# A change to a kernel

A Trainium2 kernel in raw Bass. Each change is traced through the code before it is run; then its result is given, and at the end why.

## The inputs

From the reference program:

~~~python
D_MODEL = 1024
BATCH = 1
SEQ = 512
DEPTH = 1
MEM_LEN = 256
MIX_WIDTH = D_MODEL
HGRN_WIDTH = MIX_WIDTH // 2
MLSTM_WIDTH = MIX_WIDTH - HGRN_WIDTH
HGRN_HEADS = 4
HGRN_HEAD_DIM = HGRN_WIDTH // HGRN_HEADS
MLSTM_HEADS = 4
MLSTM_HEAD_DIM = MLSTM_WIDTH // MLSTM_HEADS
CONV_WIDTH = 5
XATTN_HEADS = 4
XATTN_HEAD_DIM = D_MODEL // XATTN_HEADS
D_FF = 4 * D_MODEL
CHUNK = 64
NORM_EPS = 1e-6
MLSTM_FGATE_BIAS = 3.0
IN_SPLITS = (HGRN_WIDTH, HGRN_WIDTH, HGRN_WIDTH, HGRN_WIDTH, HGRN_WIDTH,
             MLSTM_WIDTH, MLSTM_WIDTH, MLSTM_WIDTH, MLSTM_WIDTH,
             MLSTM_HEADS, MLSTM_HEADS, MLSTM_HEADS, MLSTM_HEADS)
D_IN = 5 * HGRN_WIDTH + 4 * MLSTM_WIDTH + 4 * MLSTM_HEADS
ATT_HEADS = 8
ATT_KV_HEADS = 2
ATT_HEAD_DIM = 64
ATT_GROUP = ATT_HEADS // ATT_KV_HEADS
ATT_Q_DIM = ATT_HEADS * ATT_HEAD_DIM
ATT_KV_DIM = ATT_KV_HEADS * ATT_HEAD_DIM
WINDOW = 128
ATT_BLOCK = 128
ROPE_DIM = ATT_HEAD_DIM // 4
ROPE_THETA = 500000.0
GLA_HEADS = 4
EPS = 1e-6
def setup_inputs(seed=0):
    out = dict(first_inputs(seed))
    for name, value in second_inputs(seed + 1).items():
        if name != "x":
            out[name + "_2"] = value
    return out
def setup_inputs(seed=0):
    import zlib
    import numpy as np
    out = dict(_drawn_inputs(seed))
    spreads = {}
    factors = {'norm_xattn': 7.923,
     'norm_mem': 4.104,
     'mlstm_conv_b': 5.558,
     'attn_sink_2': 57.519,
     'norm_ple_2': 3.007}
    for name, (base, spread) in spreads.items():
        noise = np.random.default_rng([zlib.crc32(name.encode()), seed]).standard_normal(out[name].shape)
        drawn = base * np.exp(spread * noise) if base else spread * noise
        out[name] = __import__('jax').numpy.asarray(drawn.astype(out[name].dtype))
    for name, factor in factors.items():
        out[name] = (out[name] * factor).astype(out[name].dtype)
    return out
~~~

## The kernel

This version passes the check below. Parts that the changes do not touch are left out, as marked.

~~~python
from contextlib import ExitStack
from itertools import chain
import numpy as np
import concourse.bass as bass
from concourse import mybir
ALU = mybir.AluOpType
ACT = mybir.ActivationFunctionType
F32 = mybir.dt.float32
F32R = mybir.dt.float32r
I32 = mybir.dt.int32
AX = mybir.AxisListType
P = 128
S = 512
D = 1024
ST = S // P
KT = D // P
MEM = 256
MT_ = MEM // P
EPS = 1e-6
C = 128
CW = C + 1
H = 4
# ... lines 23 to 28 left out
PANEL = 4096
# ... lines 30 to 46 left out
BASE, BANK, USE = {}, [], []
_uses = [0] * 8
for _name, _count, *_where in STAGES:
    BASE[_name] = len(BANK)
# ... lines 51 to 59 left out
def build(nc, ctx, A, out):
    def sb(name, shape, dt=F32):
        return ctx.enter_context(nc.sbuf_tensor(name, shape, dt))
    x_keep = nc.dram_tensor("x_keep", (S, D), F32, kind="Internal").ap()
    def sem(name):
        return ctx.enter_context(nc.semaphore(name))
# ... lines 66 to 68 left out
    X = sb("X", [P, ST, D])
# ... lines 70 to 72 left out
    XTS = shared_r[:, 0:2 * PANEL].rearrange("p (b k s) -> p b k s", b=2, k=KT)
    XT = shared[:, 0:PANEL].rearrange("p (k s) -> p k s", k=KT)
    ident = sb("ident", [P, P])
# ... lines 76 to 82 left out
    PT = sb("PT", [P, 2, P])
    bc = sb("bc", [P, 2048])
    small = sb("small", [P, 256])
    banks = [ctx.enter_context(nc.psum_tensor(f"bank{i}", [P, S], F32)) for i in range(8)]
    class Area:
        def __init__(self, at=0, of=None):
            self.at, self.of = at, arena if of is None else of
        def take(self, *dims):
            n = int(np.prod(dims))
            a = self.of[:, self.at:self.at + n]
            self.at += n
            assert self.at <= ARENA, self.at
            if len(dims) == 1:
                return a
            names = "abcdef"[:len(dims)]
            return a.rearrange(f"p ({' '.join(names)}) -> p {' '.join(names)}", **dict(zip(names, dims)))
# ... lines 99 to 104 left out
    def S_(name):
        if name not in sems:
            sems[name] = sem(name)
        return sems[name]
    def bank_claim(pe, n):
        if USE[n]:
            pe.wait_ge(bank_free[BANK[n]], USE[n])
        return banks[BANK[n]]
    def bank_ready(ins, n):
        ins.then_inc(bank_full[BANK[n]], 1)
    def bank_written(eng, n):
        eng.wait_ge(bank_full[BANK[n]], USE[n] + 1)
    def bank_take(eng, n):
        bank_written(eng, n)
        return banks[BANK[n]]
    def bank_release(ins, n):
        ins.then_inc(bank_free[BANK[n]], 1)
    def bank_done(eng, n):
        eng.wait_ge(bank_free[BANK[n]], USE[n] + 1)
    def release_own(eng, ins, n):
        bank_release(ins, n)
        bank_done(eng, n)
    class Chain:
        def __init__(self, eng, name):
            self.eng, self.sem, self.n = eng, sem(name), 0
# ... lines 130 to 135 left out
    class Stages:
        def __init__(self, eng):
            self.eng, self.n = eng, 0
            met.append(self)
# ... lines 140 to 144 left out
    PB = {}
    own_signals = split_count = 0
    part_used = sem("part_used")
    def add(w, c0, n, base, groups=4, k0=0, kt=KT, closes=True, split=True):
        nonlocal own_signals, split_count
        count = min(4, kt)
        kp = kt // count
        first = len(parts)
        for q in range(count):
            last = closes and q == count - 1
# ... lines 155 to 162 left out
    def stage(name, w, cols, base=None, **kw):
        PB[name] = len(panels)
# ... lines 165 to 178 left out
    for half in range(2):
# ... lines 180 to 231 left out
    def par(name, i):
        which, c = COL[name]
        return PT[:, which, c + i:c + i + 1]
# ... lines 235 to 239 left out
    sm_a, sm_b, sm_c, sm_d = (small[:, 112 + 16 * i:128 + 16 * i] for i in range(4))
    pos_i = small[:, 180:184].bitcast(I32)
    invf = small[:, 184:192]
# ... lines 243 to 266 left out
    CIN = X.rearrange("p j (a s) -> p (j a) s", s=S)
# ... lines 268 to 277 left out
    NEAR = b.take(ST, 2, P)
    OFF = [b.take(3 * P) for _ in range(2)]
    b.take(2 * P)
    memx_at = b.at
    MEMX = b.take(MT_, D)
    sel = bc[0:64, 0:1024].rearrange("p (r x) -> p r x", x=P)
    SQM = Area(mixer_top + KT * S).take(MT_, D)
# ... lines 285 to 291 stand in the diff
        for j in range(n):
            last = act.activation(XS[:, j, :], src[:, j, :], ACT.Square, accum_out=ss[:, j:j + 1])
        last.then_inc(S_("norm_sq"), 1)
        act.wait_ge(S_("norm_ms"), nth(tag))
        act.activation(sd[:, 0:n], ms[:, 0:n], ACT.Sqrt).then_inc(S_("norm_sd"), 1)
        for d in range(KT):
            if whole:
                bank = bank_take(act, base + d)
                bank_release(act.activation(dst[:, d, :], bank[:, 0:n * P], ACT.Copy, scale=par(gain, d)), base + d)
            else:
                evac_hi(act, base + d, dst[:, 0, d, :], par(gain, d), n * P)
    def norm_dve(dve, link, tag, src, n, gain, dst, base, whole=False):
        dve.wait_ge(S_("norm_sq"), nth(tag))
        dve.tensor_scalar(ms[:, 0:n], ss[:, 0:n], 1.0 / D, EPS, ALU.mult, ALU.add).then_inc(S_("norm_ms"), 1)
        dve.wait_ge(S_("norm_sd"), nth(tag))
        link(dve.reciprocal(rstd[:, 0:n], sd[:, 0:n]))
        for j in range(n):
            last = dve.tensor_scalar(XS[:, j, :], src[:, j, :], rstd[:, j:j + 1], None, ALU.mult)
        last.then_inc(S_("norm_xs"), 1)
# ... lines 311 to 316 stand in the diff
    def turn_pe(pe, src, n, base):
        for d in range(KT):
            bank = bank_claim(pe, base + d)
# ... lines 320 to 329 stand in the diff
            if part["split"]:
                pe.wait_ge(S_("w_split"), part["split"])
                halves = [h.rearrange("p (k n) -> p k n", k=part["kp"]) for h in split_slot(p)]
                pairs = ((0, 0), (0, 1), (1, 0))
            else:
# ... lines 335 to 340 stand in the diff
                bank = bank_claim(pe, n) if opens else banks[BANK[n]]
                for kk in range(part["kp"]):
                    k = part["k0"] + kk
                    for a, b in pairs:
                        if fm:
                            W_, x_ = halves[a][:, kk, g * P:(g + 1) * P], x[b][:, k, 0:toks]
                            dst = bank[:, 0:toks]
                        else:
                            j, c0 = g % ST, g // ST * 512
                            x_, W_ = halves[a][:, kk, c0:c0 + cn], x[b][:, k, j * P:(j + 1) * P]
                            dst = bank[:, 0:cn]
                        first = opens and kk == 0 and (a, b) == (0, 0)
                        final = part["bank"] is not None and kk == part["kp"] - 1 and (a, b) == pairs[-1]
                        ins = pe.matmul(dst, W_, x_, start=first, stop=final)
                if part["bank"] is not None:
                    bank_ready(ins, n)
                elif g == panel["groups"] - 1:
                    ins.then_inc(part_used, 1)
                yield
    both_of = lambda t, *at: [t[:, b][at] if at else t[:, b] for b in range(2)]
    XB = [XTS[:, b] for b in range(2)]
    split_turn = [0]
    def split_parts_of(pool, link, name, count=None, skip=0, takes_over=False):
# ... lines 364 to 375 left out
    def split_hi(act, name, at, upto):
        todo = [p for w in range(PB[name], next_stage(name)) for p in panels[w]["parts"]]
        for p in todo[at[0]:upto]:
            act.wait_ge(raw_full[p % 4], 16 * (p // 4 + 1))
            part_done(act, split_parts[parts[p]["split"] - 3])
            act.activation(split_slot(p)[0], raw(p), ACT.Copy).then_inc(S_("w_hi"), 1)
# ... lines 382 to 401 left out
        for _ in range(count):
# ... lines 403 to 410 left out
    def evac_hi(act, n, dst, gain=1.0, toks=S):
        bank = bank_take(act, n)
        act.activation(dst, bank[:, 0:toks], ACT.Copy, scale=gain).then_inc(S_("x_hi"), 1)
        turned["act"] += 1
    def evac_lo(dve, n, dst, hi, gain=1.0, toks=S):
        turned["dve"] += 1
        dve.wait_ge(S_("x_hi"), turned["dve"])
        bank_release(dve.scalar_tensor_tensor(dst, banks[BANK[n]][:, 0:toks], gain, hi.bitcast(F32), ALU.mult, ALU.subtract), n)
    def add_dve(dve, base):
        for i in range(2):
            for j in range(ST):
                n = base + i * ST + j
                bank = bank_take(dve, n)
                xs = X[:, j, i * 512:(i + 1) * 512]
                bank_release(dve.tensor_tensor(xs, bank[:, :], xs, ALU.add), n)
    hg_order = [("own", 0, 0)]
    for m in range(2 * ST + 1):
        last = m % ST == ST - 1
# ... lines 429 to 464 left out
    def hg_pe(pe, steps):
        run_steps(steps, hg_first)
        for what, m, x in hg_order:
# ... lines 468 to 484 left out
            elif what == "out":
# ... lines 486 to 489 left out
                for h in range(H):
                    dst = bank[:, h * C:(h + 1) * C]
# ... lines 492 to 507 left out
    def hg_act(act):
        hi, done = [2], [0]
        def keys_of(m):
# ... lines 511 to 513 left out
            act.activation(HK, NLK[:, d, :, c * C:(c + 1) * C], ACT.Exp, scale=-1.0).then_inc(S_("h_k"), 1)
# ... lines 515 to 519 left out
        for m in range(2 * ST):
            d, i, c = chunk_of(m)
            cv = hg_view(CH, d, c)
            for l, b in enumerate(LEVELS):
# ... lines 524 to 528 left out
                act.activation(k, k, ACT.Exp, scale=-1.0 if d == 0 else 1.0).then_inc(S_("h_e"), 1)
# ... lines 530 to 673 left out
    cell_out = lambda h, t: BASE["mlstm"] + 2 * ST * h + ST + t
# ... lines 675 to 679 left out
        for _ in steps:
# ... lines 681 to 741 left out
    def conv_silu(act, part):
        for at, i in enumerate(CONV[part]):
            n = BASE["conv%d" % part] + at
            act.wait_ge(S_("conv_y"), 4 * part + at + 1)
# ... lines 746 to 748 left out
    def conv_taps(dve, link, part):
        for j in (0, 1, 3, 4):
            lo, hi = max(0, 2 - j), min(S, S + 2 - j)
            for at, i in enumerate(CONV[part]):
                n = BASE["conv%d" % part] + at
                bank = bank_take(dve, n)
                last = dve.scalar_tensor_tensor(bank[:, lo:hi], CIN[:, i, lo + j - 2:hi + j - 2], par("conv_w", 8 * j + i), bank[:, lo:hi], ALU.mult, ALU.add)
            link(last)
        dve.sem_inc(S_("conv_y"), 4)
    def head_squares(act, h):
        bank_done(act, cell_out(h, ST - 1))
        for c in range(ST):
            ins = act.activation(COUT[:, h, c * C:(c + 1) * C], MIX[:, c, 512 + h * C:512 + (h + 1) * C], ACT.Square,
                                 accum_out=head_ss[:, 2 * H * c + H + h:2 * H * c + H + h + 1])
        return ins
    def mix_act(act, link, hi):
# ... lines 765 to 781 left out
        act.activation(heads_of(head_ss, 0), heads_of(head_ss, 0), ACT.Sqrt).then_inc(S_("sd_a"), 1)
        link(act.activation(FT[0:64, :], FG[0:64, :], ACT.Abs))
        link(act.activation(FT[0:64, :], FT[0:64, :], ACT.Exp, scale=-1.0))
        act.activation(FT[0:64, :], FT[0:64, :], ACT.Ln, bias=1.0).then_inc(S_("ln_m"), 1)
# ... lines 786 to 791 left out
        act.activation(RE[0:64, :], RE[0:64, :], ACT.Exp, scale=-1.0).then_inc(S_("rows"), 1)
        for i, (dst, n) in enumerate(((ATM, BASE["gates"]), (ETM, BASE["gates"] + 1))):
# ... lines 794 to 807 left out
        act.dma_start(X[:, :, :], A["x"].rearrange("a (j p) d -> p (a j) d", p=P)).then_inc(S_("x_again"), 16)
        keys_evacuate(act, 1)
        for h in range(H):
            act.wait_ge(S_("near"), h + 1)
            act.activation(NEAR, NEAR, ACT.Exp)
            for s in range(ST):
# ... lines 814 to 816 left out
                for d in range(2):
                    cols, part = off_cols(s, d)
# ... lines 819 to 833 left out
        act.activation(heads_of(head_ss, 1), heads_of(head_ss, 1), ACT.Sqrt).then_inc(S_("sd_b"), 1)
# ... lines 835 to 849 left out
    def mix_dve(dve, link):
# ... lines 851 to 855 left out
        dve.tensor_scalar(heads_of(head_ss, 0), heads_of(head_ss, 0), 1.0 / P, EPS, ALU.mult, ALU.add).then_inc(S_("ms_a"), 1)
# ... lines 857 to 860 left out
        for j in range(MT_):
            last = dve.tensor_scalar(MEMX[:, j, :], MEMX[:, j, :], rstd[:, j:j + 1], None, ALU.mult)
        last.then_inc(S_("mem_xs"), 1)
# ... lines 864 to 894 left out
        def weigh(h, s):
            kb = bank_take(dve, score(h, s))
            dve.wait_ge(S_("dexp"), h * ST + s + 1)
            for d in range(2):
                cols, part = off_cols(s, d)
# ... lines 900 to 905 left out
        for h in range(H):
# ... lines 907 to 910 left out
            for d in range(2):
                dve.sem_inc(bank_free[BANK[spread(h, d)]], 1)
# ... lines 913 to 929 left out
        dve.tensor_scalar(heads_of(head_ss, 1), heads_of(head_ss, 1), 1.0 / P, EPS, ALU.mult, ALU.add).then_inc(S_("ms_b"), 1)
# ... lines 931 to 939 left out
        for d in range(4):
            evac_lo(dve, BASE["turn_b"] + d, XTS[:, 1, 4 + d, :], XTS[:, 0, 4 + d, :], mix_gain(4 + d))
    a = Area(ST * D)
    XQ = a.take(KT, S)
    XK = Area(memx_at).take(KT, MEM)
    XV = Area(rows_at).take(MT_, D)
    XPT = a.take(2, MT_, S)
    XPA = Area(0).take(H, ST, MEM)
    a = Area(ST * D)
    ht_at = a.at
# ... lines 950 to 955 stand in the diff
    UP = Area(3 * KT * P + S).take(S)
    PTB = Area(0).take(2, 10, P)
    GT = Area(0).take(H * ST, C)
    GO = Area(0).take(ST, D)
    a = Area(ST * D)
    GQ = a.take(H, S)
    GK = a.take(H, S)
    GV = a.take(ST, D)
# ... lines 964 to 970 left out
    PRO = a.take(3, ST, 384)
    a = Area(sco_at)
    AQ = a.take(ST, 8, 64)
    KDUP = a.take(ST, 2, 2, 64)
# ... lines 975 to 978 left out
    MERGED = Area(sco_at).take(KT, S)
# ... lines 980 to 988 left out
    GR = [bc[:, :].rearrange("p (j x) -> p j x", j=ST), Area(ST * D).take(ST, 512)]
    SGG = X.rearrange("p j (a s) -> p (j a) s", s=S)
# ... lines 991 to 1014 left out
    def xpv(pe, h):
# ... lines 1016 to 1049 left out
    def attn_pe(pe, steps):
        at = rope_steps
        for op, (what, h, x) in enumerate(att_order):
# ... lines 1053 to 1065 left out
            else:
                for i in range(3):
                    bank_done(pe, att_bank["turn", h, i])
                for i, (n, kb) in enumerate(att_pairs):
                    first = i == 0 or att_pairs[i - 1][0] != n
                    last = i == len(att_pairs) - 1 or att_pairs[i + 1][0] != n
# ... lines 1072 to 1078 left out
    def attn_act(act):
        done, place = [0], {x: k for k, x in enumerate(att_order)}
        for h in range(NH + 2):
            if h < NH:
# ... lines 1083 to 1086 left out
                for n in range(ST):
                    act.activation(PRO[:, h % 3, n, :], SCO[:, h % 2, n, :], ACT.Exp, bias=att_cell(sm_b, h)[:, n:n + 1],
                                   accum_out=att_cell(sm_c, h)[:, n:n + 1])
                act.activation(att_cell(sm_d, h), att_cell(sm_b, h), ACT.Exp, bias=sink[:, h:h + 1]).then_inc(S_("aexp"), 1)
# ... lines 1091 to 1103 left out
    def attn_dve(dve, link):
        dve.memset(SCO[:, :, 0, 0:P], NEG)
        link(dve.memset(SCO[:, :, ST - 1, 2 * P:3 * P], NEG))
        for h in range(NH + 3):
# ... lines 1108 to 1113 left out
            if h < NH:
# ... lines 1115 to 1124 left out
                dve.tensor_scalar(att_cell(sm_b, h), att_cell(sm_a, h), sink[:, h:h + 1], -1.0, ALU.max, ALU.mult).then_inc(S_("amax"), 1)
            if 1 <= h <= NH:
# ... lines 1127 to 1130 left out
                for n in range(ST):
                    last = dve.tensor_scalar(PRO[:, v % 3, n, :], PRO[:, v % 3, n, :], att_cell(head_r, v)[:, n:n + 1], None, ALU.mult)
                last.then_inc(S_("aprob"), 1)
# ... lines 1134 to 1148 left out
    def gla_pe(pe, steps):
        run_steps(steps, gla_first)
        for k, (what, m, x) in enumerate(gla_order):
# ... lines 1152 to 1161 left out
            elif what == "out":
# ... lines 1163 to 1166 left out
                for h in range(2 * x, 2 * x + 2):
                    dst = bank[:, (h % 2) * 256:(h % 2 + 1) * 256]
# ... lines 1169 to 1180 left out
    def gla_evacuate(act, done, steps_done):
        while done[0] < 12 and 16 * (done[0] // 4) + 12 + done[0] % 4 < steps_done:
# ... lines 1183 to 1185 left out
            dst = SGG[:, i, :] if i < 8 else GR[0][:, i - 8, :]
# ... lines 1187 to 1194 left out
    def gla_act(act, link):
# ... lines 1196 to 1238 left out
        act.activation(head_ss[:, 0:16], head_ss[:, 0:16], ACT.Sqrt).then_inc(S_("gla_sd"), 1)
# ... lines 1240 to 1250 left out
    def gla_dve(dve, link):
# ... lines 1252 to 1296 left out
        dve.tensor_scalar(head_ss[:, 0:16], head_ss[:, 0:16], 1.0 / 256, EPS, ALU.mult, ALU.add).then_inc(S_("gla_ms"), 1)
        dve.wait_ge(S_("gla_sd"), 1)
        link(dve.reciprocal(head_r[:, 0:16], head_ss[:, 0:16]))
        for half in range(2):
            dve.wait_ge(S_("gr"), half + 1)
            for c in range(ST):
                for h in range(2 * half, 2 * half + 2):
                    o = GO[:, c, h * 256:(h + 1) * 256]
                    last = dve.scalar_tensor_tensor(o, o, head_r[:, 4 * c + h:4 * c + h + 1], GR[half][:, c, (h % 2) * 256:(h % 2 + 1) * 256], ALU.mult, ALU.mult)
            last.then_inc(S_("gla_o"), 1)
            for d in range(4 * half, 4 * half + 4):
                evac_lo(dve, BASE["turn_gla"] + d, GTS[:, 1, d, :], GTS[:, 0, d, :], par("gla_g", d))
    def gla_turn(pe, half):
        pe.wait_ge(S_("gla_o"), half + 1)
# ... lines 1311 to 1339 left out
    def expert_product(pe, name, w, i):
        banks_ = [bank_claim(pe, x_bank[name, i, h]) for h in range(2)]
        for c in range(4):
# ... lines 1343 to 1358 left out
            else:
                ins.then_inc(bank_full[BANK[x_bank[name, i, 1]]], 1)
# ... lines 1361 to 1373 left out
        for half in range(2):
# ... lines 1375 to 1383 left out
        bank = bank_claim(pe, n)
# ... lines 1385 to 1405 left out
    def expert_act(act, i):
        for h in range(2):
# ... lines 1408 to 1411 left out
            act.sem_inc(bank_free[BANK[n]], 1)
# ... lines 1413 to 1426 left out
    def expert_choice(dve, i):
# ... lines 1428 to 1430 left out
        dve.tensor_tensor(OH[i % 2], iota[:, :].unsqueeze(1).unsqueeze(1).to_broadcast(cells),
                          SLOT[:, :, 2 * i:2 * i + 2].unsqueeze(3).to_broadcast(cells), ALU.is_equal).then_inc(S_("oh"), 1)
        dve.wait_ge(S_("oh"), i + 1)
        dve.tensor_tensor(AOH[i % 2][:, 0].rearrange("p (j e c) -> p j e c", j=ST, e=2), OH[i % 2],
                          AFF[:, :, 2 * i:2 * i + 2].unsqueeze(3).to_broadcast(cells), ALU.mult).then_inc(S_("aoh"), 1)
    def expert_gathered(dve, i):
# ... lines 1437 to 1439 left out
        for half in range(2):
            n = x_bank["x", i, half]
            bank = bank_take(dve, n)
            gain = PT[:, which, c0 + 4 * half:c0 + 4 * half + 4].unsqueeze(2).to_broadcast([P, 4, P])
            bank_release(dve.tensor_tensor(XG[i % 2][:, 4 * half:4 * half + 4, :], bank[:, :].rearrange("p (d c) -> p d c", d=4), gain, ALU.mult), n)
        n = x_bank["o", i, 0]
        bank = bank_take(dve, n)
        bank_release(dve.tensor_copy(AOH[i % 2][:, 1], bank[:, :]), n)
    def expert_dve(dve, i):
# ... lines 1449 to 1451 left out
        for h in range(2):
# ... lines 1453 to 1458 left out
            dve.sem_inc(bank_free[BANK[n]], 1)
# ... lines 1460 to 1462 left out
    def final_act(act, tag):
        for j in range(ST):
            last = act.activation(XS[:, j, :], X[:, j, :], ACT.Square, accum_out=ss[:, j:j + 1])
        last.then_inc(S_("norm_sq"), 1)
        act.wait_ge(S_("norm_ms"), nth(tag))
        act.activation(sd[:, 0:ST], ms[:, 0:ST], ACT.Sqrt).then_inc(S_("norm_sd"), 1)
    def final_dve(dve, link, tag, c0):
        dve.wait_ge(S_("norm_sq"), nth(tag))
        dve.tensor_scalar(ms[:, 0:ST], ss[:, 0:ST], 1.0 / D, EPS, ALU.mult, ALU.add).then_inc(S_("norm_ms"), 1)
        dve.wait_ge(S_("norm_sd"), nth(tag))
        link(dve.reciprocal(rstd[:, 0:ST], sd[:, 0:ST]))
        for j in range(ST):
            last = dve.scalar_tensor_tensor(X[:, j, :], X[:, j, :], rstd[:, j:j + 1], bc[:, c0:c0 + D], ALU.mult, ALU.mult)
        return last
    @block.gpsimd
    def _(pool):
        meet = Stages(pool)
        link = Chain(pool, "pool_own")
        def early(name):
            split_parts_of(pool, link, name, count=2)
        def rest(name, skip=2):
            split_parts_of(pool, link, name, skip=skip)
# ... lines 1485 to 1495 left out
        for i, c0 in enumerate((1536, 2048, 3584, 4096)):
            pool.dma_start(bc[:, i * 512:(i + 1) * 512], A["b_in"][0, c0:c0 + 512].partition_broadcast(P)).then_inc(S_("bc_in"), 16)
        for q in range(4):
            pool.dma_start(small[32 * q:32 * q + 4, 16:17], A["b_in"][0, 4608 + 4 * q:4612 + 4 * q].unsqueeze(1)).then_inc(S_("gb_in"), 16)
# ... lines 1500 to 1528 left out
        for d in range(2):
            for l, b in enumerate(LEVELS):
# ... lines 1531 to 1533 left out
                link(pool.affine_select(out=m, in_=m, compare_op=ALU.is_ge, fill=0.0, base=-lo,
                                        pattern=[[-2 * b, 64 // b], [0, b]], channel_multiplier=1))
                pool.affine_select(out=m, in_=m, compare_op=ALU.is_ge, fill=0.0, base=hi,
                                   pattern=[[2 * b, 64 // b], [0, b]], channel_multiplier=-1)
        assert lo_at[0] == 20
        pool.wait_ge(S_("wg_in"), 64)
        split_gates(WG, WGS)
        early("proj_m")
        meet()
# ... lines 1543 to 1585 stand in the diff
        meet()
        split_parts_of(pool, link, "proj_g", skip=2, count=2)
        pool.wait_ge(S_("up_in"), 32)
        meet()
        rest("proj_g", 4)
        rest("proj_v", 0)
        early("gatt")
# ... lines 1593 to 1607 left out
        pool.dma_start(X[:, :, :], x_keep.rearrange("(j p) d -> p j d", p=P)).then_inc(S_("x_back"), 16)
# ... lines 1609 to 1615 left out
        pool.dma_start(bc[:, D:2 * D], A["norm_final_2"].partition_broadcast(P)).then_inc(S_("nf_in"), 16)
        pool.wait_ge(S_("nf_in"), 32)
# ... lines 1618 to 1626 left out
    def _(pe):
        meet = Stages(pe)
        meet()
        for which in range(2):
            bank = bank_claim(pe, which)
            n = n_rows[which]
            bank_ready(pe.transpose(bank[:, 0:n], prow[0:n, which, :], ident[0:n, 0:n]), which)
        meet()
        norm_pe(pe, "n1", ST, BASE["norm_mix"])
        meet()
        for i in range(5):
            product(pe, PB["proj_h"] + i, XB, fm=i < 3)
        n = BASE["gz"]
        gates_product(pe, WGS, bank_claim(pe, n), n, 1)
        meet()
# ... lines 1642 to 1665 stand in the diff
                for j in range(ST):
                    ins = pe.transpose(bank[:, j * P:(j + 1) * P], XPA[:, h, j, k * P:(k + 1) * P], ident[:, :])
                bank_ready(ins, n)
# ... lines 1669 to 1693 stand in the diff
        steps = chain(*(product_steps(pe, PB["proj_g"] + i, XB, fm=i < 2) for i in range(4)))
        run_steps(steps, rope_steps)
        pe.wait_ge(S_("roped"), 1)
        for i in range(6):
            n = BASE["turn_qk"] + i
            bank = bank_claim(pe, n)
            for j in range(ST):
# ... lines 1701 to 1714 left out
        for _ in steps:
# ... lines 1716 to 1723 left out
        for _ in steps:
# ... lines 1725 to 1777 left out
    def _(act):
        meet = Stages(act)
        link = Chain(act, "act_own")
# ... lines 1781 to 1800 left out
        for d in range(2):
# ... lines 1802 to 1808 left out
            link(act.activation(t, t, ACT.Exp, scale=-1.0))
            split_hi(act, "proj_h", hi, 12 + 4 * d)
            act.activation(t, t, ACT.Ln, bias=1.0).then_inc(S_("ln_h"), 1)
        split_hi(act, "proj_h", hi, 20)
        for j in range(ST):
            bank_done(act, BASE["proj_h"] + 16 + j)
            act.activation(GATE[:, j, 0:512], GATE[:, j, 0:512], ACT.Silu)
        meet()
# ... lines 1817 to 1864 stand in the diff
        meet()
        act.wait_ge(S_("ang"), 1)
        act.activation(SN_[:, :, :], ANG[:, 0], ACT.Sin)
        act.activation(CS_[:, :, :], ANG[:, 0], ACT.Sin, scale=0.5).then_inc(S_("sin"), 1)
        for i in range(6):
            n = BASE["turn_qk"] + i
            bank = bank_take(act, n)
            bank_release(act.activation(QT[:, i, :] if i < 4 else KTT[:, i - 4, :], bank[:, :], ACT.Copy), n)
# ... lines 1873 to 1875 left out
        act.activation(OTS[:, 0], OT, ACT.Copy).then_inc(S_("ot_hi"), 1)
        for d in range(2):
# ... lines 1878 to 1883 left out
            act.activation(GT, GT, ACT.Ln, bias=1.0).then_inc(S_("ln_g"), 1)
# ... lines 1885 to 1894 left out
        for i in range(2):
            act.activation(XTS[:, 0, 4 * i:4 * i + 4, :], MERGED[:, 4 * i:4 * i + 4, :], ACT.Copy).then_inc(S_("mg_hi"), 1)
# ... lines 1897 to 1900 left out
        act.activation(AFF[:, :, :], AFF[:, :, :], ACT.Exp).then_inc(S_("rexp"), 1)
# ... lines 1902 to 1911 left out
        for k in range(2):
            n = BASE["turn_p"] + k
            bank = bank_take(act, n)
            bank_release(act.activation(PTT[:, k, :], bank[:, :], ACT.Copy), n)
        act.drain().then_inc(S_("ptt"), 1)
        meet()
        final_act(act, "f2")
        meet()
    @block.vector
# ... lines 1921 to 1930 stand in the diff
        meet()
        for i in range(8):
            d, h, n = i // 4, i % 4, BASE["proj_h"] + 4 + i
            bank = bank_take(dve, n)
            bank_release(dve.tensor_scalar(CH[:, d, h, :, 1:CW], bank[:, :].rearrange("p (c x) -> p c x", x=C), par("b_qf", 4 + i), None, ALU.add), n)
        dve.wait_ge(S_("chunk_mask"), 1)
        for d in range(2):
# ... lines 1938 to 1942 left out
            for h in range(H):
                z = CH[:, d, h].rearrange("p c x -> p (c x)")
                last = dve.tensor_tensor_scan(z, chunk_mask[:, :], z, 0.0, ALU.mult, ALU.add)
# ... lines 1946 to 1951 left out
        for j in range(ST):
            n = BASE["proj_h"] + 16 + j
            bank = bank_take(dve, n)
            bank_release(dve.tensor_tensor(GATE[:, j, 0:512], bank[:, :], bc[:, 512:1024], ALU.add), n)
        n = BASE["gz"]
        bank = bank_take(dve, n)
        bank_release(dve.tensor_scalar(GZ, bank[:, :], gbias, None, ALU.add), n)
        meet()
        for k in HKL:
            last = dve.memset(k, 0.0)
# ... lines 1962 to 2013 stand in the diff
            bank_release(dve.tensor_copy(AQ[:, j].rearrange("p h x -> p (h x)"), bank[:, :]), n)
        for j in range(ST):
            n = BASE["proj_a"] + 4 + j
            bank = bank_take(dve, n)
            bank_release(dve.tensor_copy(AKV[:, j, :], bank[:, 0:256]), n)
        meet()
        link(dve.tensor_copy(pos_f, pos_i))
        link(dve.tensor_tensor(ANG[:, 0], pos_f.unsqueeze(2).to_broadcast([P, ST, 8]), invf.unsqueeze(1).to_broadcast([P, ST, 8]), ALU.mult))
        link(dve.tensor_scalar(ANG[:, 1], ANG[:, 0], float(1 / (2 * np.pi)), None, ALU.mult))
# ... lines 2023 to 2046 left out
        for u in range(2):
            last = dve.tensor_copy(KDUP[:, :, :, u, :], ks)
        last.then_inc(S_("roped"), 1)
# ... lines 2050 to 2058 left out
        for d in range(2):
# ... lines 2060 to 2063 left out
            for h in range(H):
                z = CG[:, d, h].rearrange("p c x -> p (c x)")
                last = dve.tensor_tensor_scan(z, chunk_mask[:, :], z, 0.0, ALU.mult, ALU.add)
# ... lines 2067 to 2087 left out
        for i in range(2):
            dve.wait_ge(S_("mg_hi"), i + 1)
            last = dve.tensor_tensor(XTS[:, 1, 4 * i:4 * i + 4, :], MERGED[:, 4 * i:4 * i + 4, :], XTS[:, 0, 4 * i:4 * i + 4, :].bitcast(F32), ALU.subtract)
        last.then_inc(S_("merged"), 1)
# ... lines 2092 to 2103 left out
        dve.tensor_tensor(AFF[:, :, :], LG[:, :, :], sm_a[:, 0:ST].unsqueeze(2).to_broadcast([P, ST, NE]), ALU.subtract).then_inc(S_("rmax"), 1)
# ... lines 2105 to 2107 left out
        dve.tensor_tensor(AFF[:, :, :], AFF[:, :, :], sm_c[:, 0:ST].unsqueeze(2).to_broadcast([P, ST, NE]), ALU.mult).then_inc(S_("aff"), 1)
# ... lines 2109 to 2143 left out
        final_dve(dve, link, "f2", D).then_inc(S_("y_out"), 1)
        meet()
    @block.sync
    def _(sp):
        sp.dma_start(X[:, :, :], A["x"].rearrange("a (j p) d -> p (a j) d", p=P)).then_inc(S_("x_in"), 16)
        def load(p):
# ... lines 2150 to 2154 left out
            part = parts[p]
            sp.dma_start(raw(p).rearrange("p (k n) -> p k n", k=part["kp"]), part["src"]).then_inc(raw_full[p % 4], 16)
# ... lines 2157 to 2167 left out
        sp.dma_start(out.rearrange("a (j p) d -> p (a j) d", p=P), X[:, :, :]).then_inc(S_("stored"), 16)
# ... lines 2169 to 2192 left out
~~~

## The check

Each version is built for the chip and then run in the instruction-level simulator with its race detector on. The run must end, and the outputs must be finite and agree with the reference within bounds. A version can fail by a data race, a semaphore race, a deadlock, NaN or inf, wrong values, a read of memory that it has not written, or a refusal by the build. The simulator fills memory that was never written with NaN and refuses most reads of bytes that still belong to an earlier tile. The race detector takes semaphore waits and drains, with what follows from them, as order. Queue order serves between TensorE's matmuls and transposes, except in the row-tile case below; on another engine it does not order a compute instruction's write after an earlier compute instruction's read, whatever the distance. It also counts as data races, when nothing orders them, two engines on one PSUM bank and 32-partition quadrant, reads included; two matmuls from different row tiles of one tiling mode into one bank and quadrant; and two Pool instructions in which different Q7 cores both read or both write the same 16 partitions, the cores being counted from each operand's start partition. A wait on an engine's compute instruction covers its earlier compute instructions. Most reads of SBUF or PSUM bytes last written under another tensor's name are refused, padding included.

## Change 1, to the kernel above

~~~diff
--- before.py
+++ after.py
@@ -285,7 +285,7 @@
     SQH = Area(mixer_top + KT * S + MT_ * D).take(4 * ST, C)
     MEMTS = [shared_r[:, (2 * b + 1) * 2048:(2 * b + 2) * 2048].rearrange("p (k s) -> p k s", k=KT) for b in range(2)]
     XS = MIX
-    NORMS = ("n1", "n2", "n4", "f1", "n5", "n6", "n7", "f2")
+    NORMS = ("n1", "n6", "n7", "f2")
     nth = lambda tag: NORMS.index(tag) + 1
     nth_turned = lambda tag: [x for x in NORMS if x[0] == "n"].index(tag) + 1
     def norm_act(act, tag, src, n, gain, dst, base, whole=False):
@@ -311,6 +311,90 @@
         if not whole:
             for d in range(KT):
                 evac_lo(dve, base + d, dst[:, 1, d, :], dst[:, 0, d, :], par(gain, d), n * P)
+    mean8 = small[:, 224:240].rearrange("p (w i j) -> p w i j", w=2, i=2)
+    var = small[:, 240:248].rearrange("p (w j) -> p w j", w=2)
+    inv = small[:, 248:256].rearrange("p (w j) -> p w j", w=2)
+    eps_ = small[:, 17:18]
+    FUSED = ("n2", "n4", "n5")
+    fth = lambda tag: FUSED.index(tag) + 1
+    half = lambda x, j, i: x[:, j, i * 512:(i + 1) * 512]
+    def fused_act(act, tag, added, gain, dst, base):
+        act.activation(small[:, 19:20], eps_, ACT.Sqrt)
+        for i in range(2):
+            for j in range(ST):
+                bank_done(act, added + i * ST + j)
+                last = act.activation(half(XS, j, i), half(X, j, i), ACT.Square, scale=1.0 / 32.0, accum_out=mean8[:, 0, i, j:j + 1])
+        last.then_inc(S_("fused_sq"), 1)
+        act.wait_ge(S_("fused_ms"), fth(tag))
+        act.activation(var[:, 0], var[:, 0], ACT.Sqrt, bias=eps_).then_inc(S_("fused_sd"), 1)
+        act.wait_ge(S_("fused_r"), fth(tag))
+        for i in range(2):
+            act.activation(half(XS, ST - 1, i), half(X, ST - 1, i), ACT.Copy, scale=inv[:, 0, ST - 1:ST]).then_inc(S_("fused_xa"), 1)
+        for d in range(KT):
+            evac_hi(act, base + d, dst[:, 0, d, :], par(gain, d))
+    def fused_dve(dve, link, tag, added, gain, dst, base):
+        add_dve(dve, added)
+        dve.wait_ge(S_("fused_sq"), fth(tag))
+        dve.tensor_tensor(var[:, 0], mean8[:, 0, 0], mean8[:, 0, 1], ALU.add).then_inc(S_("fused_ms"), 1)
+        dve.wait_ge(S_("fused_sd"), fth(tag))
+        dve.reciprocal(inv[:, 0], var[:, 0]).then_inc(S_("fused_r"), 1)
+        dve.wait_ge(S_("fused_r"), fth(tag))
+        for i in range(2):
+            for j in range(ST - 1):
+                last = dve.tensor_scalar(half(XS, j, i), half(X, j, i), inv[:, 0, j:j + 1], None, ALU.mult)
+            last.then_inc(S_("fused_xs"), 1)
+        for d in range(KT):
+            evac_lo(dve, base + d, dst[:, 1, d, :], dst[:, 0, d, :], par(gain, d))
+    def fused_pe(pe, tag, base):
+        for d in range(KT):
+            if d % 4 == 0:
+                pe.wait_ge(S_("fused_xs"), 2 * fth(tag) - 1 + d // 4)
+                pe.wait_ge(S_("fused_xa"), 2 * fth(tag) - 1 + d // 4)
+            bank = bank_claim(pe, base + d)
+            for j in range(ST):
+                ins = pe.transpose(bank[:, j * P:(j + 1) * P], XS[:, j, d * P:(d + 1) * P], ident[:, :])
+            bank_ready(ins, base + d)
+    def final_mix_act(act, added):
+        act.activation(small[:, 19:20], eps_, ACT.Sqrt)
+        for i in range(2):
+            for j in range(ST):
+                bank_done(act, added + i * ST + j)
+                act.activation(SQX[:, j, :], half(X, j, i), ACT.Square, scale=1.0 / 32.0, accum_out=mean8[:, 0, i, j:j + 1])
+                act.wait_ge(S_("xg"), i * ST + j + 1)
+                last = act.activation(SQG[:, j, :], half(XS, j, i), ACT.Square, scale=1.0 / 32.0, accum_out=mean8[:, 1, i, j:j + 1])
+            last.then_inc(S_("final_sq"), 1)
+            act.wait_ge(S_("final_sq"), i + 1)
+        act.wait_ge(S_("fused_ms"), fth("n5"))
+        act.activation(var, var, ACT.Sqrt).then_inc(S_("fused_sd"), 1)
+        act.wait_ge(S_("fused_r"), fth("n5"))
+        for i in range(2):
+            act.activation(half(XS, ST - 1, i), half(XS, ST - 1, i), ACT.Copy, scale=inv[:, 1, ST - 1:ST]).then_inc(S_("fused_xa"), 1)
+        for d in range(KT):
+            evac_hi(act, BASE["norm_mix2"] + d, XTS[:, 0, d, :], par("norm_mix_2", d))
+    def final_mix_dve(dve, link, added):
+        dve.wait_ge(S_("nf_in"), 16)
+        for i in range(2):
+            for j in range(ST):
+                n = added + i * ST + j
+                bank = bank_take(dve, n)
+                release_own(dve, dve.tensor_tensor(half(X, j, i), bank[:, :], half(X, j, i), ALU.add), n)
+                dve.tensor_tensor(half(XS, j, i), half(X, j, i), bc[:, i * 512:(i + 1) * 512], ALU.mult).then_inc(S_("xg"), 1)
+        dve.wait_ge(S_("final_sq"), 2)
+        link(dve.tensor_tensor(var, mean8[:, :, 0], mean8[:, :, 1], ALU.add))
+        link(dve.tensor_scalar(var[:, 0], var[:, 0], EPS, None, ALU.add))
+        dve.scalar_tensor_tensor(var[:, 1], var[:, 0], EPS, var[:, 1], ALU.mult, ALU.add).then_inc(S_("fused_ms"), 1)
+        dve.wait_ge(S_("fused_sd"), fth("n5"))
+        dve.reciprocal(inv, var).then_inc(S_("fused_r"), 1)
+        dve.wait_ge(S_("fused_r"), fth("n5"))
+        for i in range(2):
+            for j in range(ST - 1):
+                last = dve.tensor_scalar(half(XS, j, i), half(XS, j, i), inv[:, 1, j:j + 1], None, ALU.mult)
+            last.then_inc(S_("fused_xs"), 1)
+        for d in range(KT):
+            evac_lo(dve, BASE["norm_mix2"] + d, XTS[:, 1, d, :], XTS[:, 0, d, :], par("norm_mix_2", d))
+        for j in range(ST):
+            last = dve.scalar_tensor_tensor(X[:, j, :], X[:, j, :], inv[:, 0, j:j + 1], bc[:, 0:D], ALU.mult, ALU.mult)
+        last.then_inc(S_("x_final"), 1)
     def norm_pe(pe, tag, n, base):
         pe.wait_ge(S_("norm_xs"), nth_turned(tag))
         turn_pe(pe, XS, n, base)
@@ -320,10 +404,13 @@
             for j in range(n):
                 ins = pe.transpose(bank[:, j * P:(j + 1) * P], src[:, j, d * P:(d + 1) * P], ident[:, :])
             bank_ready(ins, base + d)
-    def product(pe, w, x, fm, toks=S, cn=512):
-        for _ in product_steps(pe, w, x, fm, toks, cn):
+    class Hidden:
+        def __init__(self, first):
+            self.first = first
+    def product(pe, w, x, fm, toks=S, cn=512, ready=None):
+        for _ in product_steps(pe, w, x, fm, toks, cn, ready):
             pass
-    def product_steps(pe, w, x, fm, toks=S, cn=512):
+    def product_steps(pe, w, x, fm, toks=S, cn=512, ready=None):
         panel = panels[w]
         for p in panel["parts"]:
             part = parts[p]
@@ -335,6 +422,11 @@
                 pe.wait_ge(raw_full[p % 4], 16 * (p // 4 + 1))
                 halves = [raw(p).rearrange("p (k n) -> p k n", k=part["kp"])]
                 pairs = ((0, 0),)
+            for kk in range(part["kp"] if ready is not None else 0):
+                if isinstance(ready, Hidden):
+                    pe.wait_ge(S_("ht_lo"), ready.first + part["k0"] + kk + 1)
+                else:
+                    bank_done(pe, ready[part["k0"] + kk])
             for g in range(panel["groups"]):
                 n = panel["base"] + g
                 opens = p == panel["parts"][0] and not (w > 0 and not panels[w - 1]["closes"])
@@ -950,6 +1042,8 @@
     a.take(2 * 16 * S)
     HTS = Area(ht_at, arena_r).take(2, 16, S)
     HR = a.take(4, S)
+    SQX = a.take(ST, 512)
+    SQG = a.take(ST, 512)
     ZW = Area(0).take(KT, P)
     ZWS = Area(KT * P, arena_r).take(2, KT, P)
     ZT = Area(3 * KT * P).take(S)
@@ -1543,43 +1637,19 @@
         pool.memset(VM[:, :, :, C:CW], 1.0)
         hg_pool(pool, link)
         mix_pool(pool, link)
-        early("out1")
-        meet()
+        rest("out1", 0)
+        bank_written(pool, cell_out(H - 1, ST - 1))
         pool.dma_start(bc[:, 0:D], A["norm_final"].partition_broadcast(P)).then_inc(S_("nf_in"), 16)
-        rest("out1")
-        pool.wait_ge(S_("nf_in"), 16)
-        early("xqkv")
-        meet()
-        meet()
-        rest("xqkv")
-        early("xout")
-        meet()
-        meet()
-        rest("xout")
-        early("up0")
-        meet()
-        meet()
-        rest("up0")
-        early("down0")
-        meet()
-        rest("down0")
-        early("up1")
-        meet()
-        rest("up1")
-        early("down1")
-        meet()
-        rest("down1")
-        meet()
-        early("proj_a")
-        meet()
-        meet()
+        for name in ("xqkv", "xout", "up0", "down0", "up1", "down1"):
+            rest(name, 0)
+        bank_written(pool, BASE["norm_mix2"] + KT - 1)
         link(pool.memset(ZW[:, :, :], 0.0))
         zc = W2[0, :, 3840:3872].rearrange("(k p) n -> p k n", p=P)
         for i in range(2):
             pool.dma_start(ZW[:, :, 32 * i:32 * i + 16], zc[:, :, 16 * i:16 * i + 16]).then_inc(S_("zw_in"), 16)
         for i, nm in enumerate(("gla_gate_up_fwd_2", "gla_gate_up_bwd_2")):
             pool.dma_start(UP[32 * i:32 * i + 16, :], A[nm][0]).then_inc(S_("up_in"), 16)
-        rest("proj_a")
+        rest("proj_a", 0)
         pool.wait_ge(S_("zw_in"), 32)
         split_gates(ZW, ZWS)
         early("proj_g")
@@ -1642,24 +1712,22 @@
         steps = chain(*(product_steps(pe, PB["proj_m"] + i, XB, fm=i < 2) for i in range(4)))
         hg_pe(pe, steps)
         mix_pe(pe, steps)
-        meet()
+        turned_mix = [BASE["turn_a"] + d for d in range(4)] + [BASE["turn_b"] + d for d in range(4)]
         for i in range(2):
-            product(pe, PB["out1"] + i, XB, fm=False)
-        meet()
-        norm_pe(pe, "n2", ST, BASE["norm_x"])
-        meet()
+            product(pe, PB["out1"] + i, XB, fm=False, ready=turned_mix)
+        fused_pe(pe, "n2", BASE["norm_x"])
         for i in range(2):
-            product(pe, PB["xqkv"] + i, XB, fm=True)
-        meet()
+            product(pe, PB["xqkv"] + i, XB, fm=True, ready=range(BASE["norm_x"], BASE["norm_x"] + KT))
         for h in range(H):
+            bank_done(pe, BASE["xqkv"] + 2 * h + 1)
             for j in range(ST):
                 n = BASE["xscore"] + h * ST + j
                 bank = bank_claim(pe, n)
                 for k in range(2):
                     ins = pe.matmul(bank[:, 0:MEM], XQ[:, 2 * h + k, j * P:(j + 1) * P], XK[:, 2 * h + k, :], start=(k == 0), stop=(k == 1))
                 bank_ready(ins, n)
-        pe.wait_ge(S_("xprob"), 1)
         for h in range(H):
+            pe.wait_ge(S_("xprob"), h + 1)
             for k in range(MT_):
                 n = BASE["xturn"] + 2 * h + k
                 bank = bank_claim(pe, n)
@@ -1669,25 +1737,19 @@
             if h >= 1:
                 xpv(pe, h - 1)
         xpv(pe, H - 1)
-        meet()
         for i in range(2):
-            product(pe, PB["xout"] + i, XB, fm=False)
-        meet()
-        norm_pe(pe, "n4", ST, BASE["norm_mlp"])
-        meet()
-        for half in range(2):
+            product(pe, PB["xout"] + i, XB, fm=False, ready=range(BASE["xpv"], BASE["xpv"] + KT))
+        fused_pe(pe, "n4", BASE["norm_mlp"])
+        for half_ in range(2):
             for i in range(4):
-                product(pe, PB["up%d" % half] + i, XB, fm=True)
-            meet()
-            pe.wait_ge(S_("ht_lo"), 16 * (half + 1))
+                product(pe, PB["up%d" % half_] + i, XB, fm=True, ready=range(BASE["norm_mlp"], BASE["norm_mlp"] + KT))
             for i in range(4):
-                product(pe, PB["down%d" % half] + i, [HTS[:, b, (i % 2) * KT:(i % 2) * KT + KT] for b in range(2)], fm=False)
-            meet()
-        meet()
-        norm_pe(pe, "n5", ST, BASE["norm_mix2"])
-        meet()
-        product(pe, PB["proj_a"], XB, fm=False)
-        product(pe, PB["proj_a"] + 1, XB, fm=False, cn=256)
+                k0 = i % 2 * KT
+                product(pe, PB["down%d" % half_] + i, [HTS[:, b, k0:k0 + KT] for b in range(2)], fm=False, ready=Hidden(16 * half_ + k0))
+        fused_pe(pe, "n5", BASE["norm_mix2"])
+        turned_mix2 = range(BASE["norm_mix2"], BASE["norm_mix2"] + KT)
+        product(pe, PB["proj_a"], XB, fm=False, ready=turned_mix2)
+        product(pe, PB["proj_a"] + 1, XB, fm=False, cn=256, ready=turned_mix2)
         n = BASE["z"]
         gates_product(pe, ZWS, bank_claim(pe, n), n, 2)
         meet()
@@ -1817,48 +1879,48 @@
         act.wait_ge(S_("cum_h"), 1)
         hi = hg_act(act)
         mix_act(act, link, hi)
-        meet()
-        meet()
-        norm_act(act, "n2", X, ST, "norm_xattn", XTS, BASE["norm_x"])
-        meet()
+        fused_act(act, "n2", BASE["out1"], "norm_xattn", XTS, BASE["norm_x"])
         n = BASE["xqkv"]
         for i in range(8):
             bank = bank_take(act, n + i)
             bank_release(act.activation(XQ[:, i, :], bank[:, :], ACT.Copy), n + i)
-        meet()
-        for i in range(16):
-            n = BASE["xscore"] + i
-            act.wait_ge(S_("xmax"), i + 1)
-            bank_release(act.activation(XPA[:, i // ST, i % ST, :], banks[BANK[n]][:, 0:MEM], ACT.Exp, bias=sm_b[:, i:i + 1], scale=256 ** -0.5,
-                                        accum_out=sm_c[:, i:i + 1]), n)
-        for h in range(H):
+        def powers(h):
+            for i in range(ST * h, ST * h + ST):
+                n = BASE["xscore"] + i
+                act.wait_ge(S_("xmax"), i + 1)
+                bank_release(act.activation(XPA[:, i // ST, i % ST, :], banks[BANK[n]][:, 0:MEM], ACT.Exp, bias=sm_b[:, i:i + 1], scale=256 ** -0.5,
+                                            accum_out=sm_c[:, i:i + 1]), n)
+        def turned_powers(h):
             for k in range(MT_):
                 n = BASE["xturn"] + 2 * h + k
                 bank = bank_take(act, n)
                 if h >= 2:
                     bank_written(act, BASE["xpv"] + 2 * (h - 2) + 1)
                 bank_release(act.activation(XPT[:, h % 2, k, :], bank[:, :], ACT.Copy), n)
-            if h >= 1:
-                for e in range(2):
-                    evac_hi(act, BASE["xpv"] + 2 * h - 2 + e, XTS[:, 0, 2 * h - 2 + e, :])
-        for e in range(2):
-            evac_hi(act, BASE["xpv"] + 6 + e, XTS[:, 0, 6 + e, :])
-        meet()
-        meet()
-        norm_act(act, "n4", X, ST, "norm_mlp", XTS, BASE["norm_mlp"])
-        meet()
-        for half in range(2):
+        def attended(h):
+            for e in range(2):
+                evac_hi(act, BASE["xpv"] + 2 * h + e, XTS[:, 0, 2 * h + e, :])
+        powers(0)
+        powers(1)
+        turned_powers(0)
+        powers(2)
+        turned_powers(1)
+        attended(0)
+        powers(3)
+        turned_powers(2)
+        attended(1)
+        turned_powers(3)
+        attended(2)
+        attended(3)
+        fused_act(act, "n4", BASE["xout"], "norm_mlp", XTS, BASE["norm_mlp"])
+        for half_ in range(2):
             for f in range(16):
-                n = BASE["up%d" % half] + f
+                n = BASE["up%d" % half_] + f
                 bank_done(act, n)
                 link(act.activation(HR[:, f % 4, :], HR[:, f % 4, :], ACT.Square))
                 act.activation(HTS[:, 0, f, :], HR[:, f % 4, :], ACT.Copy).then_inc(S_("ht_hi"), 1)
-            meet()
-            meet()
-        final_act(act, "f1")
-        meet()
-        norm_act(act, "n5", X, ST, "norm_mix_2", XTS, BASE["norm_mix2"])
-        meet()
+        final_mix_act(act, BASE["down1"])
+        act.wait_ge(S_("x_final"), 1)
         act.dma_start(x_keep.rearrange("(j p) d -> p j d", p=P), X[:, :, :]).then_inc(S_("x_kept"), 16)
         bank = bank_take(act, BASE["z"])
         bank_release(act.activation(ZT[0:48, :], bank[0:48, :], ACT.Copy), BASE["z"])
@@ -1921,10 +1983,11 @@
     def _(dve):
         meet = Stages(dve)
         link = Chain(dve, "dve_own")
-        inv = (500000.0 ** (-np.arange(0, 16, 2, dtype=np.float32) / np.float32(16))).astype(np.float32)
+        freq = (500000.0 ** (-np.arange(0, 16, 2, dtype=np.float32) / np.float32(16))).astype(np.float32)
         meet()
         for i in range(8):
-            dve.memset(invf[:, i:i + 1], float(inv[i]))
+            dve.memset(invf[:, i:i + 1], float(freq[i]))
+        dve.memset(eps_, EPS)
         meet()
         dve.wait_ge(S_("x_in"), 16)
         norm_dve(dve, link, "n1", X, ST, "norm_mix", XTS, BASE["norm_mix"])
@@ -1962,52 +2025,43 @@
         last.then_inc(S_("h_kl"), 1)
         hg_dve(dve, link)
         mix_dve(dve, link)
-        meet()
         dve.wait_ge(S_("x_again"), 16)
-        add_dve(dve, BASE["out1"])
-        meet()
-        norm_dve(dve, link, "n2", X, ST, "norm_xattn", XTS, BASE["norm_x"])
-        meet()
-        meet()
-        for i in range(16):
-            n = BASE["xscore"] + i
-            bank = bank_take(dve, n)
-            link(dve.tensor_reduce(sm_a[:, i:i + 1], bank[:, 0:MEM], AX.X, ALU.max))
-            dve.tensor_scalar(sm_b[:, i:i + 1], sm_a[:, i:i + 1], -(256 ** -0.5), None, ALU.mult).then_inc(S_("xmax"), 1)
-        for i in range(8):
-            bank_done(dve, BASE["xscore"] + 8 + i)
-        link(dve.reciprocal(sm_d, sm_c))
-        xp = XPA.rearrange("p h j x -> p (h j) x")
-        dve.tensor_tensor(xp, xp, sm_d.unsqueeze(2).to_broadcast([P, 16, MEM]), ALU.mult).then_inc(S_("xprob"), 1)
+        fused_dve(dve, link, "n2", BASE["out1"], "norm_xattn", XTS, BASE["norm_x"])
+        def shares(h):
+            bank_done(dve, BASE["xscore"] + ST * h + ST - 1)
+            c = slice(ST * h, ST * h + ST)
+            link(dve.reciprocal(sm_d[:, c], sm_c[:, c]))
+            dve.tensor_tensor(XPA[:, h], XPA[:, h], sm_d[:, c].unsqueeze(2).to_broadcast([P, ST, MEM]), ALU.mult).then_inc(S_("xprob"), 1)
+        for h in range(H):
+            for i in range(ST * h, ST * h + ST):
+                n = BASE["xscore"] + i
+                bank = bank_take(dve, n)
+                link(dve.tensor_reduce(sm_a[:, i:i + 1], bank[:, 0:MEM], AX.X, ALU.max))
+                dve.tensor_scalar(sm_b[:, i:i + 1], sm_a[:, i:i + 1], -(256 ** -0.5), None, ALU.mult).then_inc(S_("xmax"), 1)
+            if h:
+                shares(h - 1)
+        shares(H - 1)
         for i in range(8):
             evac_lo(dve, BASE["xpv"] + i, XTS[:, 1, i, :], XTS[:, 0, i, :])
-        meet()
-        add_dve(dve, BASE["xout"])
-        meet()
-        norm_dve(dve, link, "n4", X, ST, "norm_mlp", XTS, BASE["norm_mlp"])
-        meet()
-        for half in range(2):
+        fused_dve(dve, link, "n4", BASE["xout"], "norm_mlp", XTS, BASE["norm_mlp"])
+        for half_ in range(2):
             def relu(f):
-                n = BASE["up%d" % half] + f
+                n = BASE["up%d" % half_] + f
                 bank = bank_take(dve, n)
                 if f >= 4:
-                    dve.wait_ge(S_("ht_lo"), 16 * half + f - 3)
+                    dve.wait_ge(S_("ht_lo"), 16 * half_ + f - 3)
                 bank_release(dve.tensor_scalar(HR[:, f % 4, :], bank[:, :], 0.0, None, ALU.max), n)
             def remainder(f):
-                dve.wait_ge(S_("ht_hi"), 16 * half + f + 1)
+                dve.wait_ge(S_("ht_hi"), 16 * half_ + f + 1)
                 dve.tensor_tensor(HTS[:, 1, f, :], HR[:, f % 4, :], HTS[:, 0, f, :].bitcast(F32), ALU.subtract).then_inc(S_("ht_lo"), 1)
             for f in range(16):
                 relu(f)
                 if f >= 1:
                     remainder(f - 1)
             remainder(15)
-            meet()
-            add_dve(dve, BASE["down%d" % half])
-            meet()
-        final_dve(dve, link, "f1", 0)
-        meet()
-        norm_dve(dve, link, "n5", X, ST, "norm_mix_2", XTS, BASE["norm_mix2"])
-        meet()
+            if half_ == 0:
+                add_dve(dve, BASE["down0"])
+        final_mix_dve(dve, link, BASE["down1"])
         for j in range(ST):
             n = BASE["proj_a"] + j
             bank = bank_take(dve, n)
~~~

### Trace

1. Inventory in the diff's order.
- `NORMS` shrinks to four tags.
- New `mean8`, `var`, `inv`, `eps_` in `small` columns 224:256 and 17, with scratch in column 19. New `fused_act/dve/pe` and `final_mix_act/dve`, on semaphores fused_sq, fused_ms, fused_sd, fused_r, fused_xs, fused_xa, xg, final_sq, x_final.
- `product_steps` gains `ready` waits, on ht_lo or bank_free.
- `SQX`, `SQG` (2048 floats each) are taken after `HR`.
- Pool: stage meets removed; the bc load sits behind `cell_out(H-1, ST-1)`, ZW behind norm_mix2.
- PE: meets removed, `xprob` counted per head.
- ACT: cross attention is split into `powers`, `turned_powers`, `attended`.
- DVE: `shares(h)` per head, `eps_` memset, `inv` renamed `freq`.

2. Norm counts. The tags left are n1=1, n6=2, n7=3, f2=4, and turned 1, 2, 3. FUSED gives n2=1, n4=2, n5=3. fused_xs and fused_xa rise by 2 per norm, so PE waits 1,2 / 3,4 / 5,6. fused_ms, fused_sd and fused_r rise by 1 each, and n5 waits 3 after the final increment. They agree.

3. Does the fused norm order X and XS? DVE adds into X and releases the bank; ACT's `bank_done(act, added + i * ST + j)` precedes its read of that half. ACT's squares overwrite XS (MIX), last read by PE transposes. The out1 products follow those on TensorE, and ACT waits on releases that follow out1. DVE scales j=0..2 after fused_r, and ACT scales j=3 after fused_r. PE waits for both at d=0 and d=4. mean8 and var are handed over by fused_sq, fused_ms and fused_sd. Nothing is left open there.

4. Final pair of norms. The scale 1/32 squared is 1/1024, so the two halves add to a mean over D. var0 = m0+EPS and var1 = EPS*var0 + m1, which is the second norm's variance with the first factored out. SQX is rewritten at i=1 after `act.wait_ge(S_("final_sq"), i + 1)`. DVE reads X after `release_own`. The in-place X write at the end comes after final_sq 2, which covers ACT's reads. ACT's DMA of X waits x_final. The values are right.

5. HR between the halves: DVE's relu(0..3) of half 1 has no ht_lo wait, and the meets are gone. Can it overwrite HR under `remainder(12..15)`? `add_dve(dve, BASE["down0"])` comes between. Its bank_full needs the closing down panel, before which PE waited `ready.first + part["k0"] + kk + 1`, up to 8+7+1=16. That count orders the remainders before the relus. HTS in half 1 is written only after up1 banks, which follow down0 on PE.

6. Pool. `bank_written(pool, cell_out(H - 1, ST - 1))` precedes the DMA into bc 0:1024. The mixer's `sel` readers are in left-out lines; a PE read issued before that matmul is covered. ZW at arena 0 is written after the last norm_mix2 transpose, so XS is no longer read by PE. The total of ARENA with SQX and SQG cannot be formed; ARENA's value is left out.

7. Cross attention on PE, in program order. The first loop issues all 16 scores:
`bank = bank_claim(pe, n)` for n = xscore+0 .. xscore+15. Only after that does the second loop do `pe.wait_ge(S_("xprob"), h + 1)` and claim xturn+0. A claim is `pe.wait_ge(bank_free[BANK[n]], USE[n])`. `bank_written` waits for USE+1 on full and `bank_done` for USE+1 on free, so USE is the number of earlier uses of the bank. A claim therefore needs the previous user of that bank released.

8. Who releases the scores? DVE only reads them, with `tensor_reduce` and xmax. The release is on ACT's Exp in `powers(h)`, four scores per head. ACT's order is `powers(0)`, `powers(1)`, `turned_powers(0)`, `powers(2)`, and so on. After the first two, scores 0..7 are released and 8..15 are not.

9. Next on ACT is `turned_powers(0)`: `bank = bank_take(act, n)` with n = xturn+0, a wait for PE's transpose of head 0. Can PE reach it?
- Scores 0..7: claimed, exponentiated and released by powers(0) and powers(1).
- Scores 8..15: PE has to claim all eight before leaving the first loop. None is released while ACT sits in turned_powers(0), so they need eight different banks.
- There are exactly eight (`for i in range(8)`). With all eight in use, PE gets through the first loop.
- xprob 1: DVE's `shares(0)` follows scores 4..7 and waits for release of score 3, so it arrives. That wait is met.
- xturn+0: whichever bank BANK names, its latest user is one of scores 8..15. The claim needs that score's Exp, in powers(2) or powers(3), which stand behind turned_powers(0) on ACT.

10. Does the left-out STAGES table offer a way out? With fewer than eight banks for the scores, PE stops earlier. With four banks, score 12 needs score 8 released, again by powers(2). With seven, score 15 needs score 8. With eight, xturn+0 is the ninth live claim. No assignment with a use counter escapes this. The two scores of a pair do not share a bank use either, since each n has its own claim and release and always uses columns 0:MEM.

11. Does anything else supply bank_free? DVE's remaining work there is the maxima for 8..15, `shares(1)` (met by powers(1)), then `shares(2)`, which waits on `BASE["xscore"] + ST * h + ST - 1` = score 11, unreleased. DVE stops too. Pool only splits weights and stops for slots. The removed ACT loop ran all 16 Exps before its first xturn take; that order is gone, while PE's order stayed "all scores, then turns". ACT executes its queue in order, strict FIFO as the Trainium skill's "TensorE: Matmul & The Clock Gate" has it, so powers(2) cannot overtake.

12. Weighing: the norm rewrites, the HR reuse and the hidden-layer waits trace clean on the printed lines. The cycle is PE (claim xturn+0) waits for ACT's Exp of a score in 8..15, while ACT waits for PE's xturn+0. It does not depend on timing and is met at the first head of cross attention, before any later stage. The forecast is a deadlock.

Verdict before the run: it deadlocks (chance of passing: 4 in 100).

### Result

The version deadlocked.

~~~text
DeadlockException: Deadlock detected!
simulate(): machine quiescent with 47 timeline(s) still parked — deadlock:
  core 0 I-11426: parked on SemWait { wait: SyncWait { sync_type: semaphore, id: 100, ant_name: Some("bank_full0"), wait_mode: sem_ge_imm, wait_value: Some(42), wait_reg: None }, receive_overhead_ns: 8 }
  core 0 I-13414: parked on SemWait { wait: SyncWait { sync_type: semaphore, id: 111, ant_name: Some("bank_free3"), wait_mode: sem_ge_imm, wait_value: Some(51), wait_reg: None }, receive_overhead_ns: 7 }
[cut]
~~~

## Why change 1 failed

Another version passed the same check. Against the failing version:

~~~diff
--- before.py
+++ after.py
@@ -1902,11 +1902,11 @@
                 evac_hi(act, BASE["xpv"] + 2 * h + e, XTS[:, 0, 2 * h + e, :])
         powers(0)
         powers(1)
+        powers(2)
         turned_powers(0)
-        powers(2)
+        powers(3)
         turned_powers(1)
         attended(0)
-        powers(3)
         turned_powers(2)
         attended(1)
         turned_powers(3)
~~~

ACT and PE wait for each other in cross attention. PE's first loop claims a bank for all 16 scores before its second loop claims `BASE["xturn"]`. `bank_claim` waits until every earlier use of the bank is released, and only ACT's Exp in `powers(h)` releases a score. ACT runs `powers(0)`, `powers(1)`, then `turned_powers(0)`, whose `bank_take` waits for PE's first turn. Scores 8 to 15 are still unreleased. They can fill at most the eight banks, so the turn's claim needs one of them freed, by a `powers` call that stands behind ACT's wait.

The message prints parked waits on `bank_full0` >= 42 and `bank_free3` >= 51. Likely the first is ACT's take of the turn; the second fits DVE's `shares(2)` waiting for score 11, if scores rotate over the banks. Both instructions are given only by number, `I-11426` and `I-13414`, without their engine or line.

The repair moves `powers(2)` before `turned_powers(0)` and `powers(3)` before `turned_powers(1)`. Twelve scores are then released when ACT waits for the first turn. This cures the cycle, as the passing run confirms.

The deciding rule comes from the code: a claim needs the previous user's release, and each engine works in its written order. The waits are real semaphores, so a chip would hang too (not run); the Trainium skill's hang page lists unsatisfiable semaphore waits as a cause.

The trace in hindsight. The forecast was right. Step 9 decided it: the first turn is a ninth live claim while scores 8 to 15 hold eight banks. Step 10 closes the left-out STAGES table by counting: with seven banks in rotation, score 15 needs score 8, and unevenly shared banks stop PE no later. Step 11's wait of `shares(2)` on score 11 recounts as 4*2+3. Step 11's line on Pool and step 6's on `sel` readers and the space total rest on left-out lines. The passing run settles the doubts about `SQX`, `SQG`, `HR`, the `bc` load and the norm counts under the check, since the repair leaves them unchanged; it settles nothing about the chip.

To carry over. When a consumer's loop is split per head while the producer still issues all heads first, count the bank claims the producer must make before the consumer's next wait is met, and check that enough releases stand ahead of that wait.
